# A change to a kernel

A Trainium2 kernel in Tile. Each change is traced through the code before it is run; then its result is given, and at the end why.

## The inputs

From the reference program:

~~~python
D_MODEL = 1024
BATCH = 1
SEQ = 512
DEPTH = 2
GRID_W = 64
CTX_LEN = 256
SSD_HEADS = 16
SSD_HEAD_DIM = 64
SSD_INNER = SSD_HEADS * SSD_HEAD_DIM
SSD_GROUPS = 2
SSD_STATE = 128
SSD_CONV = 5
SSD_CHUNK = 128
SSD_XBC = SSD_INNER + 2 * SSD_GROUPS * SSD_STATE
HG_HEADS = 8
HG_DK = 128
HG_DV = D_MODEL // HG_HEADS
HG_INNER_K = HG_HEADS * HG_DK
HG_INNER_V = HG_HEADS * HG_DV
HG_CHUNK = 64
IN_SIZES = (SSD_INNER, SSD_XBC, 2 * SSD_HEADS, HG_INNER_K, 2 * HG_INNER_K, HG_INNER_V, HG_INNER_V)
IN_TOTAL = sum(IN_SIZES)
MIX_OUT = SSD_INNER + HG_INNER_V
CONF_KERNEL = 31
D_FF = 2816
FFN_CONV = 3
N_EVEN = (DEPTH + 1) // 2
N_ODD = DEPTH // 2
ALPHA = (2 * DEPTH) ** 0.25
BETA = (8 * DEPTH) ** -0.25
EPS = 1e-5
F32 = jnp.float32
kernel_name = 'hybrid_ssd_hgrn2_conformer_dit_trunk'
_first_inputs = setup_inputs
_narrow_inputs = setup_inputs
~~~

The reference program's inputs, by name, type and shape:

~~~text
x: float32 [1, 512, 1024]
c: float32 [1, 1024]
ctx: float32 [1, 256, 1024]
c_ctx: float32 [1024]
ada_w: float32 [2, 1024, 6144]
ada_b: float32 [2, 6144]
post_ln_g: float32 [2, 2, 1024]
post_ln_b: float32 [2, 2, 1024]
mix_w_in: float32 [1, 1024, 7712]
ssd_conv_w: float32 [1, 5, 1536]
ssd_conv_b: float32 [1, 1536]
ssd_dt_bias: float32 [1, 2, 16]
ssd_a_log: float32 [1, 2, 16]
ssd_d: float32 [1, 16]
ssd_norm_w: float32 [1, 1024]
hg_lb_raw: float32 [1, 1024]
hg_norm_w: float32 [1, 1024]
mix_w_out: float32 [1, 2048, 1024]
conf_w1: float32 [1, 1024, 2048]
conf_b1: float32 [1, 2048]
conf_dw_w: float32 [1, 31, 1024]
conf_dw_b: float32 [1, 1024]
conf_ln_g: float32 [1, 1024]
conf_ln_b: float32 [1, 1024]
conf_w2: float32 [1, 1024, 1024]
conf_b2: float32 [1, 1024]
ffn_w_up: float32 [2, 1024, 5632]
ffn_conv_w: float32 [2, 3, 3, 2816]
ffn_conv_b: float32 [2, 2816]
ffn_w_down: float32 [2, 2816, 1024]
~~~

## The kernel

This version passes the check below. Parts that the changes do not touch are left out, as marked.

~~~python
from contextlib import ExitStack, nullcontext
import numpy as np
import concourse.bass as bass
import concourse.tile as tile
from concourse import mybir
F32 = mybir.dt.float32
F32R = mybir.dt.float32r
BF16 = mybir.dt.bfloat16
I32 = mybir.dt.int32
AF = mybir.ActivationFunctionType
ALU = mybir.AluOpType
AX = mybir.AxisListType
PSUM = bass.MemoryType.PSUM
P = 128
D = 1024
KT = D // P
T = 512
TC = 256
NCH = T // P
NCC = TC // P
H = 16
HD = 64
GH = 8
DFF = 2816
FT = DFF // P
DEPTH = 2
GW = 64
GR = T // GW
ALPHA = (2 * DEPTH) ** 0.25
EPS = 1e-5
KC = 31
C_Z = 0
C_XS = 1024
C_B = 2048
C_C = 2304
C_DT = 2560
C_Q = 2592
C_F = 3616
C_V = 5664
C_G = 6688
GRP = 3
NW1, NC1 = 5, 3
TAIL_W, TAIL_D, TAIL_C = (2, 1), (2, 1), (4, 2)
WB, NWB = 4, 6
HALVES = ((0, T // 2), (T // 2, T))
def weight_blocks():
    order = []
    def fm(w, col, kt=KT):
        order.extend((w, k * P, col) for k in range(kt))
    def tm(w, col, n, kt=KT):
        order.extend((w, k * P, col + j * P) for k in range(kt) for j in range(n))
# ... lines 52 to 74 left out
    def rest(w, first, tail, kt):
        for i in range(first, KT):
            fm(w, i * P, kt)
        for i in reversed(range(KT - tail[0], KT - tail[1])):
            fm(w, i * P, kt)
    rest("wout", NW1, TAIL_W, 16)
    def pairs(w, second, n):
        cols = [c for i in range(n) for c in (second + i * P, i * P)]
        order.extend([None] * (-len(order) % WB))
        order.extend((w, k * P, c) for k in range(KT) for c in cols[:GRP])
        for c in cols[GRP:]:
            fm(w, c)
    def ffn(layer):
        pairs(f"up{layer}", DFF, FT)
        rest(f"dn{layer}", 0, TAIL_D, FT)
    ffn(0)
    pairs("cw1", D, KT)
# ... lines 92 to 95 left out
ORDER = weight_blocks()
NWT = (len(ORDER) + WB - 1) // WB
PCOL = {}
def _cols():
    n = 0
    for name, cnt in (
        ("adab", DEPTH * 6 * 8), ("plg", 32), ("plb", 32), ("xcw", 60), ("xcb", 12), ("snw", 8), ("hnw", 8),
        ("cb1", 16), ("cdw", KC * 8), ("cdb", 8), ("clg", 8), ("clb", 8), ("cb2", 8),
        ("fcw", DEPTH * 9 * FT), ("fcb", DEPTH * FT),
    ):
        PCOL[name] = n
        n += cnt
    return n
NPC = _cols()
R_C, R_CC, R_DTB, R_AL, R_D = 0, 1024, 2048, 2080, 2112
NROW = 2128
def ap(t, off, dims):
    a = t[:]
    return bass.AP(tensor=a.tensor, offset=a.offset + off, ap=[list(a.ap[0])] + [list(d) for d in dims])
class Stop(Exception):
    pass
class Net:
    def __init__(self, tc, A, O, dbg=None, upto=None):
        self.tc, self.nc, self.A, self.O = tc, tc.nc, A, O
        self.dbg, self.upto = dbg or {}, upto
        self.es = ExitStack()
        self.stacks = []
        self.wpos = 0
        self.wtiles = []
        self.after = None
    def stack(self):
        s = ExitStack()
        self.stacks.append(s)
        return s
    def pool(self, name, bufs=1, space=None, side=None):
        kw = {"space": space} if space is not None else {}
        if side:
            kw["side"] = side
        return self.tc.tile_pool(name=name, bufs=bufs, reuse_waits="tile", **kw)
    def dump(self, name, t):
        if name in self.dbg:
            self.nc.sync.dma_start(out=self.dbg[name], in_=t)
    LA = NWB - 1
    lo_pool = False
    def _wload(self):
        i = len(self.wtiles)
        nc = self.nc
        raw = self.wraw.tile([P, WB * P], F32, tag="wraw", name=f"wraw{i}")
        nc.sync.dma_start(out=raw, in_=self.A["wst"][i])
        hi = self.whi.tile([P, WB * P], F32R, tag="whi", name=f"whi{i}")
        nc.scalar.copy(hi, raw)
        lo = self.wlo.tile([P, WB * P], F32R, tag="wlo", name=f"wlo{i}")
        eng = nc.gpsimd if self.lo_pool else nc.vector
        eng.tensor_tensor(out=lo, in0=raw, in1=hi.bitcast(F32), op=ALU.subtract)
        self.wtiles.append((hi, lo))
    def wblock(self, expect, n=1):
        while ORDER[self.wpos] is None:
            self.wpos += 1
        p = self.wpos
        assert ORDER[p] == expect, (ORDER[p], expect)
        self.wpos += n
        i, j = divmod(p, WB)
        self.prefetch(i + 1 + self.LA)
        assert j + n <= WB
        hi, lo = self.wtiles[i]
        return hi[:, j * P:(j + n) * P], lo[:, j * P:(j + n) * P]
    def prefetch(self, upto=None):
        if upto is None:
            upto = -(-self.wpos // WB) + NWB
        while len(self.wtiles) < min(NWT, upto):
            self._wload()
    def mm3w(self, ps, w, a, start, stop):
        mm = self.nc.tensor.matmul
        mm(ps, w[0], a[0], start=start, stop=False)
        mm(ps, w[0], a[1], start=False, stop=False)
        mm(ps, w[1], a[0], start=False, stop=stop)
    def mm3a(self, ps, a, w, start, stop):
        mm = self.nc.tensor.matmul
        mm(ps, a[0], w[0], start=start, stop=False)
        mm(ps, a[0], w[1], start=False, stop=False)
        mm(ps, a[1], w[0], start=False, stop=stop)
    def fm(self, pool, w, col, act, kt=KT, tag="mm", n=T, also=None):
        ps = pool.tile([P, n], F32, tag=tag, name="ps")
        ps2 = pool.tile([P, also[1]], F32, tag=tag, name="ps2") if also else None
        blocks = [self.wblock((w, k * P, col)) for k in range(kt)]
        for k in range(kt):
            self.mm3w(ps, blocks[k], act(k), k == 0, k == kt - 1)
        if also:
            for k in range(kt):
                self.mm3w(ps2, blocks[k], also[0](k), k == 0, k == kt - 1)
        return (ps, ps2) if also else ps
    def pc(self, name, i):
        c = PCOL[name] + i
        return self.pcol[:, c:c + 1]
    def rsqrt(self, y, v, tmp, itmp):
        ve = self.nc.vector
        ve.tensor_scalar(out=itmp, in0=v.bitcast(I32), scalar1=1, scalar2=None, op0=ALU.logical_shift_right)
        ve.tensor_scalar(out=y.bitcast(I32), in0=itmp, scalar1=-1.0, scalar2=float(0x5F3759DF), op0=ALU.mult, op1=ALU.add)
        for _ in range(3):
            ve.tensor_tensor(out=tmp, in0=y, in1=y, op=ALU.mult)
            ve.scalar_tensor_tensor(out=tmp, in0=tmp, scalar=-0.5, in1=v, op0=ALU.mult, op1=ALU.mult)
            ve.scalar_tensor_tensor(out=y, in0=tmp, scalar=1.5, in1=y, op0=ALU.add, op1=ALU.mult)
    def ada(self, layer, j, i, cond=None, out=None, raw=None):
        nc = self.nc
        n = layer * 48 + j * 8 + i
        if raw is None:
            raw = self.adap.tile([P, D], F32, tag="ada", name=f"ada{n}")
            nc.sync.dma_start(out=raw, in_=self.A["adaw"][n])
        col = self.mod[:, n:n + 1] if out is None else out
        junk = self.adap.tile([P, D], BF16, tag="junk", name="junk", bufs=1)
        nc.vector.tensor_tensor_reduce(out=junk, in0=raw, in1=self.sc if cond is None else cond, scale=1.0,
                                       scalar=self.pc("adab", n), op0=ALU.mult, op1=ALU.add, accum_out=col)
        return raw
    def ada_some(self, n):
        with self.tc.issue_after(self.after.ins) if self.after is not None else nullcontext():
            for _ in range(n):
                if self.ada_todo:
                    self.ada(*self.ada_todo.pop(0))
    def modc(self, layer, j, i=None):
        b = layer * 48 + j * 8
        return self.mod[:, b:b + 8] if i is None else self.mod[:, b + i:b + i + 1]
    def run(self):
        nc, tc, es, A = self.nc, self.tc, self.es, self.A
        with es:
            cst = es.enter_context(self.pool("cst"))
            self.cst = cst
            self.pcol = cst.tile([P, NPC], F32, name="pcol")
            self.mod = cst.tile([P, DEPTH * 48], F32, name="mod")
            self.tri = cst.tile([P, 5 * P], F32, name="tri")
            self.ident = self.tri[:, 0:P]
            self.le, self.ge, self.gt, self.lt = (self.tri[:, (1 + i) * P:(2 + i) * P] for i in range(4))
            self.ones = cst.tile([P, P], F32, name="ones")
            self.sc = cst.tile([P, D], F32, name="sc")
            self.tb2 = cst.tile([P, 8], F32, name="tb2")
            nc.sync.dma_start(out=self.sc, in_=bass.AP(tensor=A["rows"].tensor, offset=R_C, ap=[[0, P], [1, D]]))
            na = DEPTH * 48
            nc.sync.dma_start(out=self.pcol[:, 0:na], in_=A["pcol"][:, 0:na])
            nc.gpsimd.memset(self.ones, 1.0)
# ... lines 234 to 244 left out
    def stop(self, name):
        if self.upto == name:
            raise Stop
    def modulated(self, x, s1, sh, hi, lo, tmp):
        nc = self.nc
        nc.scalar.activation(out=hi, in_=x, func=AF.Identity, bias=sh, scale=s1)
        nc.vector.tensor_scalar(out=tmp, in0=x, scalar1=s1, scalar2=sh, op0=ALU.mult, op1=ALU.add)
        nc.vector.tensor_tensor(out=lo, in0=tmp, in1=hi.bitcast(F32), op=ALU.subtract)
    def conv5(self, ps, n, ci, tmps, out=None):
        nc = self.nc
        acc = tmps.tile([P, n], F32, tag=f"cacc{n}", name="cacc")
        nc.scalar.activation(out=acc, in_=ps, func=AF.Identity, bias=self.pc("xcb", ci), scale=self.pc("xcw", 2 * 12 + ci))
        for tap in (0, 1, 3, 4):
            d = tap - 2
            t0, t1 = max(0, -d), n - max(0, d)
            nc.vector.scalar_tensor_tensor(out=acc[:, t0:t1], in0=ps[:, t0 + d:t1 + d], scalar=self.pc("xcw", tap * 12 + ci),
                                           in1=acc[:, t0:t1], op0=ALU.mult, op1=ALU.add)
        out = acc if out is None else out
        nc.scalar.activation(out=out, in_=acc, func=AF.Silu)
        return out
    def to_tokens(self, src, dst, n, mi):
        nc = self.nc
        pt = mi.tile([P, n, P], F32, tag="mi", name="pt")
        for c in range(n):
            nc.tensor.transpose(pt[:, c, :], src[:, c * P:(c + 1) * P], self.ident)
        nc.scalar.copy(dst, pt)
    def mixer(self):
# ... lines 272 to 274 left out
        hhi = h0.tile([P, KT, T], F32R, name="hhi")
        hlo = h0.tile([P, KT, T], F32R, name="hlo")
        bc = mx.enter_context(self.pool("bc"))
        y = bc.tile([P, NCH, D], F32, name="y")
        gq = self.stack()
        hc = gq.enter_context(self.pool("hc"))
        chi = hc.tile([P, KT, TC], F32R, name="chi")
        clo = hc.tile([P, KT, TC], F32R, name="clo")
        act = lambda k: (hhi[:, k, :], hlo[:, k, :])
        actc = (lambda k: (chi[:, k, :], clo[:, k, :]), TC)
        acth = lambda k, c: ((hhi[:, k, c * P:(c + 1) * P], hlo[:, k, c * P:(c + 1) * P]) if c < NCH else
                             (chi[:, k, (c - NCH) * P:(c - NCH + 1) * P], clo[:, k, (c - NCH) * P:(c - NCH + 1) * P]))
        qs = hc.tile([P, 2, T], F32, name="qs")
        rows = hc.tile([P, NROW - R_DTB], F32, name="rows")
        ss = self.stack()
        sz = ss.enter_context(self.pool("sz")).tile([P, NCH, D], F32, name="sz")
        bp = ss.enter_context(self.pool("bp"))
        bfm = bp.tile([P, 2, T], F32, name="bfm")
        cfm = bp.tile([P, 2, T], F32, name="cfm")
        btok = bp.tile([P, 2, NCH + NCC, P], F32, name="btok")
        smod = self.cst.tile([P, 24], F32, name="smod")
        modx = self.cst.tile([P, 16], F32, name="modx")
        st = self.stack()
        tmps = st.enter_context(self.pool("st", 2))
        KEEP = 4
        self.adap = st.enter_context(self.pool("adap", 2 * KEEP + 2))
        raws = {}
        self.lo_pool = True
        with self.pool("pst", 1, PSUM) as pst:
            pcc = self.stack()
            scp = pcc.enter_context(self.pool("psc", 1, PSUM)).tile([P, D], F32, name="scp")
            scc = tmps.tile([P, D], F32, name="scc", bufs=1)
            nc.scalar.activation(out=self.sc, in_=self.sc, func=AF.Silu)
            nc.scalar.copy(scp, self.sc)
            qq = pst.tile([P, 2, T], F32, tag="qq", name="qq")
            banks = [pst.tile([P, T], F32, name=f"b{m}") for m in range(4)] + [qq[:, m, :] for m in range(2)]
            cols = (C_C, C_C + P, C_B, C_B + P, C_Q, C_Q + P)
            for k in range(KT):
                raws[k] = self.ada(0, 1, k, scp), self.ada(0, 0, k, scp)
                xk = tmps.tile([P, T], F32, tag="xk", name="xk", bufs=3)
                dma = nc.sync.dma_start(out=xk, in_=A["xT"][k])
                nc.vector.tensor_scalar_add(smod[:, k:k + 1], self.modc(0, 1, k), 1.0)
                tmp = tmps.tile([P, T], F32, tag="htmp", name="htmp")
# ... lines 318 to 320 left out
            with self.tc.issue_after(dma.ins):
                nc.sync.dma_start(out=self.pcol[:, DEPTH * 48:], in_=A["pcol"][:, DEPTH * 48:])
                nc.sync.dma_start(out=scc, in_=bass.AP(tensor=A["rows"].tensor, offset=R_CC, ap=[[0, P], [1, D]]))
                nc.sync.dma_start(out=self.tri, in_=A["tri"])
# ... lines 325 to 334 left out
            sccp = pst.tile([P, D], F32, tag="qq", name="sccp")
            nc.scalar.activation(out=sccp, in_=scc, func=AF.Silu)
            scc = sccp
            for k in reversed(range(KT)):
                kept = raws[k] if k >= KT - KEEP else (None, None)
                self.ada(0, 1, k, scc, modx[:, 8 + k:9 + k], kept[0])
                self.ada(0, 0, k, scc, modx[:, k:k + 1], kept[1])
                xk = tmps.tile([P, TC], F32, tag="xk", name="xk", bufs=3)
                nc.sync.dma_start(out=xk, in_=A["ctxT"][k])
                nc.vector.tensor_scalar_add(smod[:, 8 + k:9 + k], modx[:, 8 + k:9 + k], 1.0)
                tmp = tmps.tile([P, TC], F32, tag="htmp", name="htmp")
# ... lines 346 to 365 left out
        for g in range(2):
            ps = mm.tile([P, TC], F32, tag="mm", name="ps")
# ... lines 368 to 371 left out
        for g in range(2):
# ... lines 373 to 375 left out
            xct = sp.tile([P, NCC, 512], F32, tag="xct", name="xct")
# ... lines 377 to 392 left out
        o = op.tile([P, NCH, D], F32, name="o")
        so = op.tile([P, H // 2 * NCH], F32, name="so")
        gl = self.stack()
        gp = gl.enter_context(self.pool("gla", 1))
        self.msk = gp.tile([P, 7 * P], I32, name="msk")
        nc.sync.dma_start(out=self.msk, in_=A["msk"])
        gd = gl.enter_context(self.pool("gla2", 2))
        self.adap = gl.enter_context(self.pool("adap", 2))
        for hp in range(4):
            v = gd.tile([P, NCH + NCC, 2 * P], F32, tag="v", name="v")
            blocks = [self.wblock(("win", k * P, C_V + hp * 2 * P), 2) for k in range(KT)]
            for c in range(0, NCH + NCC, 2):
                ps = mm.tile([P, 2, 2 * P], F32, tag="mm", name="psv")
# ... lines 406 to 412 left out
        for q in range(2):
            sg = gd.tile([P, NCH, 2 * P], F32, tag="vf"[q], name="sg")
# ... lines 415 to 422 left out
    def dt_stage(self, act, actc, sp, sx, mm, mi, rows):
        nc = self.nc
        NC6 = NCH + NCC
        wd = sx.tile([P, KT, 32], F32, name="wd")
        nc.gpsimd.dma_start(out=wd, in_=self.A["wdt"])
        wh = sx.tile([P, KT, 32], F32R, name="wh")
        wl = sx.tile([P, KT, 32], F32R, name="wl")
        nc.scalar.copy(wh, wd)
        nc.vector.tensor_tensor(out=wl, in0=wd, in1=wh.bitcast(F32), op=ALU.subtract)
        dfm = sx.tile([32, T + TC], F32, name="dfm")
        for a_, n, off in ((act, T, 0), (actc[0], TC, T)):
            ps = mm.tile([P, n], F32, tag="mm", name="ps")
# ... lines 435 to 437 left out
        pt = mi.tile([P, NC6, 32], F32, tag="mi", name="ptd")
        for c in range(NC6):
            nc.tensor.transpose(pt[:, c, :], dfm[:, c * P:(c + 1) * P], self.ident[:32, :32])
        x = sx.tile([P, NC6, 32], F32, name="dtx")
        nc.vector.tensor_tensor(out=x, in0=pt, in1=ap(rows, 0, [[0, NC6], [1, 32]]), op=ALU.add)
        e = sx.tile([P, NC6, 32], F32, name="dte")
        z = sx.tile([P, NC6, 32], F32, name="dtz")
        pw = sx.tile([P, NC6, 32], F32, name="dtp")
# ... lines 446 to 456 left out
        dt = sp.tile([P, NC6, 2, H], F32, name="dt")
        nc.vector.scalar_tensor_tensor(out=dt[:].rearrange("p c d h -> p c (d h)"), in0=pw, scalar=2.0, in1=x, op0=ALU.mult, op1=ALU.add)
        ea = sx.tile([P, 32], F32, name="ea")
        nc.scalar.activation(out=ea, in_=rows[:, R_AL - R_DTB:R_AL - R_DTB + 32], func=AF.Exp)
        a = sp.tile([P, NC6, 2, H], F32, name="a")
# ... lines 462 to 464 left out
        p1 = mi.tile([P, 4, NC6, H], F32, tag="mi", name="p1")
        p2 = mi.tile([P, 2, NC6, H], F32, tag="mi", name="p2")
# ... lines 467 to 471 left out
        ef = sp.tile([P, 4, NC6, H], F32, name="ef")
        dtot = sp.tile([P, 2, NC6, H], F32, name="dtot")
        nc.scalar.activation(out=ef, in_=p1, func=AF.Exp)
        nc.scalar.activation(out=dtot, in_=p2, func=AF.Exp)
        wdec = sp.tile([P, 2, NC6, H], F32, name="wdec")
# ... lines 477 to 481 left out
    def zproj(self, i, sz, acth, pool, tag, col=C_Z, dst=None):
        blocks = [self.wblock(("win", k * P, col + i * 2 * P), 2) for k in range(KT)]
        dst = i if dst is None else dst
        for c in range(0, NCH, 2):
            ps = pool.tile([P, 2, 2 * P], F32, tag=tag, name="psz")
            for j in range(2):
                for k in range(KT):
                    self.mm3a(ps[:, j, :], acth(k, c + j), blocks[k], k == 0, k == KT - 1)
            self.nc.scalar.activation(out=sz[:, c:c + 2, dst * 2 * P:(dst + 1) * 2 * P], in_=ps, func=AF.Silu)
    def rstd(self, pool, ssq, n, cnt):
        v, r, t = (pool.tile([P, n], F32, tag=f"{x}{n}", name=x) for x in ("v", "r", "t"))
        it = pool.tile([P, n], I32, tag=f"i{n}", name="it")
        self.nc.vector.tensor_scalar(out=v, in0=ssq, scalar1=1.0 / cnt, scalar2=EPS, op0=ALU.mult, op1=ALU.add)
        self.rsqrt(r, v, t, it)
        return r
    def ssd(self, g, y, xct, bfm, cfm, btok, dts, rows, sz, sp, tmps, lv, mi):
        nc = self.nc
        dt, a, ef, dtot, wdec = dts
        NC6 = NCH + NCC
        ch = lambda t, d, c: t[:, d, c, g * GH:(g + 1) * GH]
        heads = lambda t: t.rearrange("p (h d) -> p h d", h=GH)
        def bch(t, n):
            return bass.AP(tensor=t.tensor, offset=t.offset, ap=[list(t.ap[0]), [1, t.shape[1]], [0, n]])
        def weigh(c, d):
            src = y[:, c, g * 512:(g + 1) * 512] if c < NCH else xct[:, c - NCH, :]
            xd = tmps.tile([P, 512], F32, tag="xd", name="xd")
            nc.vector.tensor_tensor(out=heads(xd[:]), in0=heads(src), in1=bch(ch(wdec, d, c), HD), op=ALU.mult)
            return xd
        def carry(new, old, u, d, c):
            tmp = tmps.tile([P, 512], F32, tag="ctmp", name="ctmp", bufs=1)
            nc.vector.tensor_tensor(out=heads(tmp[:]), in0=heads(old), in1=bch(ch(dtot, d, c), HD), op=ALU.mult)
            nc.vector.tensor_tensor(out=new, in0=tmp, in1=u, op=ALU.add)
        sb = sp.tile([P, NCH, 512], F32, tag="sb", name="sb")
        sf = tmps.tile([P, 512], F32, tag="sf", name="sf")
        for d, dst in ((0, sf[:]), (1, sb[:, NCH - 1, :])):
            u = mi.tile([P, 512], F32, tag="mi", name="u0")
# ... lines 518 to 521 left out
        for c in range(NCH - 1, 0, -1):
            u = mi.tile([P, 512], F32, tag="mi", name="u")
            nc.tensor.matmul(u, btok[:, g, c, :], weigh(c, 1), start=True, stop=True)
            carry(sb[:, c - 1, :], sb[:, c, :], u, 1, c)
        pcb = lv.tile([P, NCH, P], F32, tag="lv", name="pcb")
        for c in range(NCH):
            nc.tensor.matmul(pcb[:, c, :], bfm[:, g, c * P:(c + 1) * P], cfm[:, g, c * P:(c + 1) * P], start=True, stop=True)
        cbm = sp.tile([P, 2, NCH, P], F32, tag="cbm", name="cbm")
# ... lines 530 to 532 left out
        ssq = tmps.tile([P, NCH], F32, tag="ssq", name="ssq")
        for c in range(NCH):
            yp = mi.tile([P, 512], F32, tag="mi", name="yp")
            for hq in range(2):
                h0 = g * GH + hq * 4
                r = tmps.tile([P, 2, 4, P], F32, tag="r", name="r", bufs=1)
                seg = lv.tile([P, 4, P], F32, tag="lv", name="seg")
# ... lines 540 to 544 left out
                e = tmps.tile([P, 4, P], F32, tag="e", name="e")
                nc.scalar.activation(out=e, in_=seg, func=AF.Exp)
                w = tmps.tile([P, 4, P], F32, tag="w", name="w")
# ... lines 548 to 552 left out
                for j in range(4):
                    hh = hq * 4 + j
                    nc.tensor.matmul(yp[:, hh * HD:(hh + 1) * HD], e[:, j, :], y[:, c, (g * GH + hh) * HD:(g * GH + hh + 1) * HD], start=True, stop=True)
            xd = weigh(c, 0) if c < NCH - 1 else None
            offs = []
            for d in range(2):
                po = mi.tile([P, 512], F32, tag="mi", name="po")
                nc.tensor.matmul(po, cfm[:, g, c * P:(c + 1) * P], sf if d == 0 else sb[:, c, :], start=True, stop=True)
                t = tmps.tile([P, 512], F32, tag="yo", name="yo")
                nc.vector.tensor_tensor(out=heads(t[:]), in0=heads(po[:]), in1=bch(ch(ef, d, c), HD), op=ALU.mult)
# ... lines 563 to 571 left out
            if xd is not None:
                u = mi.tile([P, 512], F32, tag="mi", name="u")
                nc.tensor.matmul(u, btok[:, g, c, :], xd, start=True, stop=True)
                sf2 = tmps.tile([P, 512], F32, tag="sf", name="sf")
# ... lines 576 to 581 left out
    def gla(self, h, v, act, actc, qs, o, so, gp, gd, mm, lv, mi):
        nc = self.nc
        TT = nc.vector.tensor_tensor
        f = gd.tile([P, 2, T], F32, tag="f", name="f")
        kq = gd.tile([P, 4, T], F32, tag="kq", name="kq")
        fc = gd.tile([P, 2, TC], F32, tag="fc", name="fc", bufs=1)
        kc = gd.tile([P, 2, TC], F32, tag="kc", name="kc", bufs=1)
# ... lines 589 to 599 left out
        while m < TC:
# ... lines 601 to 603 left out
            if n > 2:
                t2 = gp.tile([P, 2, n // 2], F32, tag=f"tc{n}", name="tc")
                TT(out=t2, in0=t[:, :, 0::2], in1=t[:, :, 1::2], op=ALU.mult)
                t = t2
            n //= 2
            m *= 2
        s = gp.tile([P, 2, NCH, P], F32, tag="s", name="s")
        pk = mi.tile([P, 2 * NCC, P], F32, tag="mi", name="pk")
        for d in range(2):
            for c in range(NCC):
                nc.tensor.transpose(pk[:, d * NCC + c, :], kc[:, d, c * P:(c + 1) * P], self.ident)
        kt = gp.tile([P, 2 * NCC, P], F32, tag="kt", name="ktc", bufs=2)
        nc.scalar.copy(kt, pk)
        pu = mi.tile([P, 2, P], F32, tag="mi", name="pu")
        for d in range(2):
            for c in range(NCC):
                nc.tensor.matmul(pu[:, d, :], kt[:, d * NCC + c, :], v[:, NCH + c, :], start=c == 0, stop=c == NCC - 1)
            nc.scalar.copy(s[:, d, 0 if d == 0 else NCH - 1, :], pu[:, d, :])
        p = gd.tile([P, NCH, P], F32, tag="p", name="p")
        kd = gp.tile([P, T], F32, tag="kg", name="kd", bufs=2)
        TT(out=kd, in0=kq[:, 0, :], in1=kq[:, 1, :], op=ALU.add)
        ps = lv.tile([P, NCH, P], F32, tag="lv", name="lev")
        for c in range(NCH):
            nc.tensor.matmul(ps[:, c, :], kd[:, c * P:(c + 1) * P], q[:, c * P:(c + 1) * P], start=True, stop=True)
        nc.scalar.copy(p, ps)
        TT(out=kq[:, 2, :], in0=f[:, 1, :], in1=q, op=ALU.mult)
        TT(out=kq[:, 3, :], in0=f[:, 0, :], in1=q, op=ALU.mult)
        t, n, m, lev = f, T, 1, 0
        while m < P:
            nb = T // (2 * m)
            kg = gp.tile([P, T], F32, tag="kg", name="kg", bufs=2)
            nc.scalar.copy(ap(kg, 0, [[2 * m, nb], [m, 2], [1, m]]), ap(kq, 0, [[2 * m, nb], [T + m, 2], [1, m]]))
            ps = lv.tile([P, NCH, P], F32, tag="lv", name="lev")
            for c in range(NCH):
                nc.tensor.matmul(ps[:, c, :], kg[:, c * P:(c + 1) * P],
                                 ap(kq, 2 * T + c * P, [[2 * m, P // (2 * m)], [T + m, 2], [1, m]]), start=True, stop=True)
            nc.vector.copy_predicated(p, ap(self.msk, lev * P, [[0, NCH], [1, P]]), ps)
            kap = ap(kq, 0, [[T + m, 2], [2 * m, nb], [1, m]])
            TT(out=kap, in0=kap, in1=ap(t, 1, [[n - 1, 2], [2, nb], [0, m]]), op=ALU.mult)
            qb = ap(kq, 2 * T, [[2 * m, nb], [1, m]])
            TT(out=qb, in0=qb, in1=ap(t, n + 1, [[2, nb], [0, m]]), op=ALU.mult)
            qf = ap(kq, 3 * T + m, [[2 * m, nb], [1, m]])
            TT(out=qf, in0=qf, in1=ap(t, 0, [[2, nb], [0, m]]), op=ALU.mult)
            t2 = gp.tile([P, 2, n // 2], F32, tag=f"t{n}", name="t")
            self.after = TT(out=t2, in0=t[:, :, 0::2], in1=t[:, :, 1::2], op=ALU.mult)
            if lev < self.ADA_HEAD:
                self.ada_some(1)
            t, n, m, lev = t2, n // 2, m * 2, lev + 1
        for d in range(2):
            cs = list(range(NCH - 1)) if d == 0 else list(range(NCH - 1, 0, -1))
            pk = mi.tile([P, NCH, P], F32, tag="mi", name="pk")
            kt = gp.tile([P, NCH, P], F32, tag="kt", name="kt", bufs=2)
            for c in cs:
                nc.tensor.transpose(pk[:, c, :], kq[:, d, c * P:(c + 1) * P], self.ident)
            lo = min(cs)
            nc.scalar.copy(kt[:, lo:lo + NCH - 1, :], pk[:, lo:lo + NCH - 1, :])
            pu = mi.tile([P, NCH, P], F32, tag="mi", name="pu")
            for c in cs:
                nc.tensor.matmul(pu[:, c, :], kt[:, c, :], v[:, c, :], start=True, stop=True)
            for c in cs:
                nc.vector.scalar_tensor_tensor(out=s[:, d, c + 1 if d == 0 else c - 1, :], in0=s[:, d, c, :], scalar=t[:, d, c:c + 1],
                                               in1=pu[:, c, :], op0=ALU.mult, op1=ALU.add)
        po = mi.tile([P, NCH, P], F32, tag="mi", name="po")
        for c in range(NCH):
            tok = slice(c * P, (c + 1) * P)
            nc.tensor.matmul(po[:, c, :], p[:, c, :], v[:, c, :], start=True, stop=False)
            nc.tensor.matmul(po[:, c, :], kq[:, 3, tok], s[:, 0, c, :], start=False, stop=False)
            nc.tensor.matmul(po[:, c, :], kq[:, 2, tok], s[:, 1, c, :], start=False, stop=True)
        nc.scalar.copy(o[:, :, h * P:(h + 1) * P], po)
        for c in range(NCH):
            nc.scalar.activation(out=po[:, c, :], in_=po[:, c, :], func=AF.Square, accum_out=so[:, h * NCH + c:h * NCH + c + 1])
    ADA_HEAD, ADA_DOWN = 5, 6
    def gate(self, o, sg, r, h, n):
        for i in range(n):
            for src in (ap(r, (h + i) % 4 * NCH, [[1, NCH], [0, P]]), sg[:, :, i * P:(i + 1) * P]):
                oh = o[:, :, (h + i) * P:(h + i + 1) * P]
                self.nc.vector.tensor_tensor(out=oh, in0=oh, in1=src, op=ALU.mult)
    def merge(self, mx, ox, y, o, so, acth):
        nc = self.nc
        TT = nc.vector.tensor_tensor
        op = self.stack()
        mp = op.enter_context(self.pool("mop"))
        ohi = mp.tile([P, 16, T], F32R, name="ohi")
        olo = mp.tile([P, 16, T], F32R, name="olo")
        ps_ = self.stack()
        tm = ps_.enter_context(self.pool("mtmp", 2))
        mm = ps_.enter_context(self.pool("mm", 5, PSUM))
        mi = ps_.enter_context(self.pool("mi", 3, PSUM))
        def proj(base, half):
            bk = [mm.tile([P, 512], F32, tag="mm", name="psz") for _ in range(NCH)]
            for k in range(KT):
                w = self.wblock(("win", k * P, base + half * 512), 4)
                for c in range(NCH):
                    self.mm3a(bk[c], acth(k, c), w, k == 0, k == KT - 1)
            return bk
        def emit(src, wname, half, off):
            for i in range(4):
                pt = mi.tile([P, NCH, P], F32, tag="mi", name="pt")
                for c in range(NCH):
                    nc.tensor.transpose(pt[:, c, :], src[:, c, half * 512 + i * P:half * 512 + (i + 1) * P], self.ident)
                col = self.pc(wname, half * 4 + i)
                n = off + half * 4 + i
                nc.scalar.activation(out=ohi[:, n, :], in_=pt[:].rearrange("p c t -> p (c t)"), func=AF.Identity, scale=col)
                nc.vector.scalar_tensor_tensor(out=olo[:, n, :], in0=pt[:].rearrange("p c t -> p (c t)"), scalar=col,
                                               in1=ohi[:, n, :].bitcast(F32), op0=ALU.mult, op1=ALU.subtract)
        for half in range(2):
            emit(y, "snw", half, 0)
        emit(o, "hnw", 0, 8)
        r = self.rstd(tm, so[:, 4 * NCH:], 4 * NCH, P)
        sg = tm.tile([P, NCH, 512], F32, name="sg", bufs=1)
        for c, ps in enumerate(proj(C_G, 1)):
            nc.scalar.activation(out=sg[:, c, :], in_=ps, func=AF.Silu)
        self.gate(o, sg, r, 4, 4)
        emit(o, "hnw", 1, 8)
        self.dump("mo", ohi.bitcast(F32))
        ps_.close()
        self.stop("merge")
        ox.close()
        es = self.es
        self.x = es.enter_context(self.pool("x", side="right")).tile([P, KT, T], F32, name="x")
        self.work = es.enter_context(self.pool("work", 4, side="right"))
        self.mm = es.enter_context(self.pool("mm", 5, PSUM))
        self.lnps = es.enter_context(self.pool("lnps", 1, PSUM))
        for k in range(KT):
            nc.sync.dma_start(out=self.x[:, k, :], in_=self.A["xT"][k])
            nc.scalar.mul(self.x[:, k, :], self.x[:, k, :], ALPHA)
        self.lo_pool = True
        ln = self.ln_start()
        bk = [self.mm.tile([P, T], F32, tag="mm", name="psg") for _ in range(NW1)]
        for k in range(16):
            for i in range(NW1):
                self.mm3w(bk[i], self.wblock(("wout", k * P, i * P)), (ohi[:, k, :], olo[:, k, :]), k == 0, k == 15)
        for i in range(NW1):
            self.ln_add(ln, i, self.residual(bk[i], 0, 2, i))
        self.project(ln, "wout", lambda k: (ohi[:, k, :], olo[:, k, :]), 16, 0, 2, TAIL_W, first=NW1)
        op.close()
        mx.close()
        self.adap = es.enter_context(self.pool("adap", 2, side="right"))
        self.post(ln, 0, 0)
    def project(self, ln, w, act, kt, layer, j, tail, then=None, first=0):
        tail, keep = tail
        for i in range(first, KT - tail):
            ps = self.fm(self.mm, w, i * P, act, kt=kt)
            self.ln_add(ln, i, self.residual(ps, layer, j, i))
            if then:
                then(i)
        last = range(KT - tail, KT)
        kept = {}
        ln.append([])
        for t0, t1 in HALVES:
            for i in last:
                ps = self.mm.tile([P, t1 - t0], F32, tag="mm", name="psh")
                blocks = kept.get(i) or [self.wblock((w, k * P, i * P)) for k in range(kt)]
                if i >= KT - keep:
                    kept[i] = blocks
                for k in range(kt):
                    self.mm3w(ps, blocks[k], [a[:, t0:t1] for a in act(k)], k == 0, k == kt - 1)
                self.ln_add(ln, i, self.residual(ps, layer, j, i, t0, t1), t0, t1)
            ln[3].append(self.ln_stats(ln, t0, t1))
            last = last[::-1]
    def residual(self, ps, layer, j, i, t0=0, t1=T):
        r = self.x[:, i, t0:t1]
        self.after = self.nc.vector.scalar_tensor_tensor(out=r, in0=ps, scalar=self.modc(layer, j, i), in1=r, op0=ALU.mult, op1=ALU.add)
        return self.x[:, i, :]
    def ln_start(self):
        a1 = self.work.tile([P, T], F32, tag="a1", name="a1", bufs=1)
        a2 = self.work.tile([P, T], F32, tag="a2", name="a2", bufs=1)
        return [a1, a2, {}]
    def ln_add(self, ln, i, r, t0=0, t1=T, eng=None):
        nc = self.nc
        eng = eng or nc.vector
        a1, a2, rs = ln[:3]
        first = i == 0
        if t0 == 0:
            rs[i] = r
        r = r[:, t0:t1]
        if first:
            nc.scalar.activation(out=a2[:, t0:t1], in_=r, func=AF.Square)
            return
        sq = self.work.tile([P, t1 - t0], F32, tag="t", name="sq")
        nc.scalar.activation(out=sq, in_=r, func=AF.Square)
        eng.tensor_tensor(out=a1[:, t0:t1], in0=(rs[0] if i == 1 else a1)[:, t0:t1], in1=r, op=ALU.add)
        eng.tensor_tensor(out=a2[:, t0:t1], in0=a2[:, t0:t1], in1=sq, op=ALU.add)
    def ln_stats(self, ln, t0, t1):
        nc = self.nc
        a1, a2, rs = ln[:3]
        n = (t1 - t0) // P
        sm = self.lnps.tile([P, 2 * n], F32, tag="sm", name="sm")
        for j, a in enumerate((a1, a2)):
            for c in range(n):
                nc.tensor.matmul(sm[:, j * n + c:j * n + c + 1], a[:, t0 + c * P:t0 + (c + 1) * P], self.ones[:, 0:1], start=True, stop=True)
        sw = lambda name, w, dt=F32: self.work.tile([P, w], dt, tag=f"{name}{w}", name=name, bufs=2)
        st, v, r, tmp, it = sw("st", 2 * n), sw("v", n), sw("rs", n), sw("vt", n), sw("vi", n, I32)
        nc.vector.tensor_scalar_mul(st, sm, 1.0 / D)
        mu = st[:, 0:n]
        nc.vector.tensor_tensor(out=tmp, in0=mu, in1=mu, op=ALU.mult)
        nc.vector.scalar_tensor_tensor(out=v, in0=st[:, n:], scalar=EPS, in1=tmp, op0=ALU.add, op1=ALU.subtract)
        pb = self.lnps.tile([P, 2, t1 - t0], F32, tag="pb", name="pb", bufs=2 if n < NCH else 1)
        for c in range(n):
# ... lines 803 to 807 left out
    def ln_normed(self, ln, pb, i, t0, t1, pool):
        n = pool.tile([P, t1 - t0], F32, tag="t", name="n")
        self.nc.vector.tensor_tensor(out=n, in0=ln[2][i][:, t0:t1], in1=pb[:, 0, :], op=ALU.subtract)
        self.nc.vector.tensor_tensor(out=n, in0=n, in1=pb[:, 1, :], op=ALU.mult)
        return n
    def group(self, w, cols):
        pss = [self.mm.tile([P, T], F32, tag="mm", name="psg") for _ in cols]
        blocks = [[self.wblock((w, k * P, c)) for c in cols] for k in range(KT)]
        for t0, t1 in HALVES:
            for k in range(KT):
                a = [x[:, t0:t1] for x in self.act(k)]
                for ps, b in zip(pss, blocks[k]):
                    self.mm3w(ps[:, t0:t1], b, a, k == 0, k == KT - 1)
        return pss
    def split(self, x, hi, lo):
        nc = self.nc
        nc.scalar.copy(hi, x)
        return nc.vector.tensor_tensor(out=lo, in0=x, in1=hi.bitcast(F32), op=ALU.subtract)
    def post(self, ln, layer, which):
        nc = self.nc
        V = nc.vector
        b = (layer * 2 + which) * 8
        pg, pb = (self.pcol[:, PCOL[n] + b:PCOL[n] + b + 8] for n in ("plg", "plb"))
        last = layer == DEPTH - 1 and which == 1
        if not last:
            nl = layer + which
            sh, sc = (self.modc(nl, j) for j in ((3, 4) if which == 0 else (0, 1)))
            cg, cb, ag, ab = (self.work.tile([P, 8], F32, tag=n, name=n, bufs=1) for n in ("cg", "cb", "ag", "ab"))
            V.scalar_tensor_tensor(out=cg, in0=sc, scalar=1.0, in1=pg, op0=ALU.add, op1=ALU.mult)
            V.scalar_tensor_tensor(out=cb, in0=sc, scalar=1.0, in1=pb, op0=ALU.add, op1=ALU.mult)
            V.tensor_tensor(out=cb, in0=cb, in1=sh, op=ALU.add)
            V.tensor_scalar_mul(ag, pg, ALPHA)
            V.tensor_scalar_mul(ab, pb, ALPHA)
            if which == 1:
                V.tensor_tensor(out=self.tb2, in0=self.pcol[:, PCOL["cb2"]:PCOL["cb2"] + 8], in1=self.modc(nl, 2), op=ALU.mult)
                V.tensor_tensor(out=ab, in0=ab, in1=self.tb2, op=ALU.add)
            self.hx = self.stack()
            hp = self.hx.enter_context(self.pool("h1"))
            hhi = hp.tile([P, KT, T], F32R, name="h1hi")
            hlo = hp.tile([P, KT, T], F32R, name="h1lo")
            self.act = lambda k: (hhi[:, k, :], hlo[:, k, :])
            h32 = self.mm.tile([P, 2, T // 2], F32, tag="mm", name="h32")
        self.prefetch()
        if last:
            op = self.es.enter_context(self.pool("out", 8))
        for (t0, t1), p in zip(HALVES, ln[3]):
            for i in range(KT):
                if last:
                    n = self.ln_normed(ln, p, i, t0, t1, op)
                    nc.scalar.activation(out=n, in_=n, func=AF.Identity, scale=pg[:, i:i + 1], bias=pb[:, i:i + 1])
                    nc.sync.dma_start(out=self.O["out"][i][:, t0:t1], in_=n)
                    continue
                n = self.x[:, i, t0:t1]
                V.tensor_tensor(out=n, in0=n, in1=p[:, 0, :], op=ALU.subtract)
                V.tensor_tensor(out=n, in0=n, in1=p[:, 1, :], op=ALU.mult)
                h = hhi[:, i, t0:t1]
                nc.scalar.activation(out=h, in_=n, func=AF.Identity, scale=cg[:, i:i + 1], bias=cb[:, i:i + 1])
                if i % 2 and t0:
                    V.tensor_scalar(out=h32[:, i % 2, :], in0=n, scalar1=cg[:, i:i + 1], scalar2=cb[:, i:i + 1], op0=ALU.mult, op1=ALU.add)
                else:
                    nc.scalar.activation(out=h32[:, i % 2, :], in_=n, func=AF.Identity, scale=cg[:, i:i + 1], bias=cb[:, i:i + 1])
                self.after = V.tensor_tensor(out=hlo[:, i, t0:t1], in0=h32[:, i % 2, :], in1=h.bitcast(F32), op=ALU.subtract)
        if not last:
            self.rest = (ag, ab)
        self.dump(f"x{layer}{which}", self.x)
    def next_x(self, n):
        ag, ab = self.rest
        for i in range(n * KT // 4, (n + 1) * KT // 4):
            self.nc.scalar.activation(out=self.x[:, i, :], in_=self.x[:, i, :], func=AF.Identity, scale=ag[:, i:i + 1], bias=ab[:, i:i + 1])
    def ffn(self, layer):
        nc = self.nc
        fx = self.stack()
        gp = fx.enter_context(self.pool("g"))
        ghi = gp.tile([P, FT, T], F32R, name="ghi")
        glo = gp.tile([P, FT, T], F32R, name="glo")
        grid = lambda t: t[:].rearrange("p (r c) -> p r c", r=GR)
        cols = [c for i in range(FT) for c in (DFF + i * P, i * P)]
        ready = self.group(f"up{layer}", cols[:GRP])
        nxt = lambda c: ready.pop(0) if ready else self.fm(self.mm, f"up{layer}", c, self.act)
        for i in range(FT):
            pg = nxt(DFF + i * P)
            pv = nxt(i * P)
            acc = self.work.tile([P, T], F32, tag="t", name="acc")
            wcol = lambda dy, dx: self.pc("fcw", (layer * 9 + dy * 3 + dx) * FT + i)
            nc.scalar.activation(out=acc, in_=pg, func=AF.Identity, scale=wcol(1, 1), bias=self.pc("fcb", layer * FT + i))
            for dy in range(3):
                for dx in range(3):
                    if dy == dx == 1:
                        continue
                    r0, r1 = max(0, 1 - dy), GR - max(0, dy - 1)
                    c0, c1 = max(0, 1 - dx), GW - max(0, dx - 1)
                    o = grid(acc)[:, r0:r1, c0:c1]
                    nc.vector.scalar_tensor_tensor(out=o, in0=grid(pg)[:, r0 + dy - 1:r1 + dy - 1, c0 + dx - 1:c1 + dx - 1],
                                                   scalar=wcol(dy, dx), in1=o, op0=ALU.mult, op1=ALU.add)
            nc.scalar.activation(out=acc, in_=acc, func=AF.Gelu)
            nc.vector.tensor_tensor(out=acc, in0=acc, in1=pv, op=ALU.mult)
            self.after = self.split(acc, ghi[:, i, :], glo[:, i, :])
            if 1 <= i <= 4:
                self.next_x(i - 1)
            if layer == DEPTH - 1:
                self.ada_some(1)
        ln = self.ln_start()
        self.project(ln, f"dn{layer}", lambda k: (ghi[:, k, :], glo[:, k, :]), FT, layer, 5, TAIL_D, lambda i: self.ada_some(0 if layer else self.ADA_DOWN))
        fx.close()
        self.hx.close()
        self.post(ln, layer, 1)
        self.stop(f"ffn{layer}")
    def conformer(self):
        nc = self.nc
        PAD = 16
        cx = self.stack()
        cp = cx.enter_context(self.pool("cf"))
        ct = cx.enter_context(self.pool("cft", 2))
        cdw = self.pcol[:, PCOL["cdw"]:PCOL["cdw"] + KC * 8]
        whi = cp.tile([P, KC * 8], F32R, name="cwhi")
        wlo = cp.tile([P, KC * 8], F32R, name="cwlo")
        self.split(cdw, whi, wlo)
        cr = cp.tile([P, KT, T], F32, name="cr")
        ln = self.ln_start()
        warm = cp.tile([P, 1], F32, name="warm")
        cols = [c for i in range(KT) for c in (D + i * P, i * P)]
        ready = self.group("cw1", cols[:GRP])
        nxt = lambda c: ready.pop(0) if ready else self.fm(self.mm, "cw1", c, self.act)
        pbs = []
        for ip in range(0, KT, 2):
            us = []
            for i in (ip, ip + 1):
                pg = nxt(D + i * P)
                pa = nxt(i * P)
                sg = self.work.tile([P, T], F32, tag="t", name="sg")
                nc.scalar.activation(out=sg, in_=pg, func=AF.Sigmoid, bias=self.pc("cb1", 8 + i))
                if ip < KT - 2:
                    u = self.lnps.tile([P, T], F32, tag="pb", name="u", bufs=2)
                else:
                    u = ct.tile([P, T], F32, tag="u", name="u")
                nc.vector.scalar_tensor_tensor(out=u, in0=pa, scalar=self.pc("cb1", i), in1=sg, op0=ALU.add, op1=ALU.mult)
                uhi = ct.tile([P, T + 2 * PAD], F32R, tag="uhi", name="uhi", bufs=4)
                ulo = ct.tile([P, T + 2 * PAD], F32R, tag="ulo", name="ulo", bufs=4)
                for t in (uhi, ulo):
                    nc.gpsimd.memset(t[:, 0:PAD].bitcast(F32), 0.0)
                    nc.gpsimd.memset(t[:, PAD + T:].bitcast(F32), 0.0)
                self.split(u, uhi[:, PAD:PAD + T], ulo[:, PAD:PAD + T])
                us.append((u, uhi, ulo))
            self.next_x(ip // 2)
            pet = self.PE_TAPS[ip // 2]
            mid = KC // 2
            pcs = [self.mm.tile([P, T], F32, tag="mm", name="pc") for _ in us]
            for i, (u, _, _) in zip((ip, ip + 1), us):
                nc.scalar.activation(out=cr[:, i, :], in_=u, func=AF.Identity, scale=self.pc("cdw", mid * 8 + i), bias=self.pc("cdb", i))
            last = ip == KT - 2
            if last:
                nc.scalar.activation(out=warm, in_=self.ones[:, 0:1], func=AF.Silu)
            for i, pc, (u, uhi, ulo) in zip((ip, ip + 1), pcs, us):
                for n, tap in enumerate(pet):
                    wc = slice(tap * 8 + i, tap * 8 + i + 1)
                    dhi = ct.tile([P, P], F32R, tag="dhi", name="dhi", bufs=4)
                    dlo = ct.tile([P, P], F32R, tag="dlo", name="dlo", bufs=4)
                    nc.scalar.mul(dhi, self.ident, whi[:, wc].bitcast(F32))
                    nc.scalar.mul(dlo, self.ident, wlo[:, wc].bitcast(F32))
                    s = slice(PAD + tap - mid, PAD + tap - mid + T)
                    self.mm3w(pc, (dhi, dlo), (uhi[:, s], ulo[:, s]), n == 0, n == len(pet) - 1)
            for h0, h1 in HALVES if last else ((0, T),):
                for tap in range(KC):
                    if tap in pet or tap == mid:
                        continue
                    d = tap - mid
                    t0, t1 = max(h0, -d), min(h1, T - d)
                    for (u, _, _), i in zip(us, (ip, ip + 1)):
                        acc = cr[:, i, :]
                        nc.vector.scalar_tensor_tensor(out=acc[:, t0:t1], in0=u[:, t0 + d:t1 + d], scalar=self.pc("cdw", tap * 8 + i),
                                                       in1=acc[:, t0:t1], op0=ALU.mult, op1=ALU.add)
                for pc, i in zip(pcs, (ip, ip + 1)):
                    nc.vector.tensor_tensor(out=cr[:, i, h0:h1], in0=cr[:, i, h0:h1], in1=pc[:, h0:h1], op=ALU.add)
                for i in (ip, ip + 1):
                    self.ln_add(ln, i, cr[:, i, :], h0, h1, eng=nc.vector if last else nc.gpsimd)
                if last:
                    pbs.append(self.ln_stats(ln, h0, h1))
        shi = cp.tile([P, KT, T], F32R, name="shi")
        slo = cp.tile([P, KT, T], F32R, name="slo")
        self.prefetch()
        for (t0, t1), p in zip(HALVES, pbs):
            for k in range(KT):
                n = self.ln_normed(ln, p, k, t0, t1, self.work)
                nc.scalar.activation(out=n, in_=n, func=AF.Silu, scale=self.pc("clg", k), bias=self.pc("clb", k))
                self.split(n, shi[:, k, t0:t1], slo[:, k, t0:t1])
        self.act = lambda k: (shi[:, k, :], slo[:, k, :])
        bk = self.group("cw2", [i * P for i in range(NC1)])
        ln = self.ln_start()
        for i in range(NC1):
            self.ln_add(ln, i, self.residual(bk[i], 1, 2, i))
        self.project(ln, "cw2", self.act, KT, 1, 2, TAIL_C, first=NC1)
        cx.close()
        self.hx.close()
        self.post(ln, 1, 0)
        self.stop("conf")
    PE_TAPS = tuple(tuple(t for t in range(n) if t != KC // 2) for n in (10, 10, 12, 17))
def build(tc, A, O, dbg=None, upto=None):
    Net(tc, A, O, dbg, upto).run()
def layout(inp):
    f = {k: np.asarray(v) for k, v in inp.items()}
    mats = {"win": f["mix_w_in"][0], "wout": f["mix_w_out"][0], "cw1": f["conf_w1"][0], "cw2": f["conf_w2"][0]}
    for l in range(DEPTH):
        mats[f"up{l}"] = f["ffn_w_up"][l]
        mats[f"dn{l}"] = f["ffn_w_down"][l]
    wst = np.zeros((NWT, P, WB * P), np.float32)
    for n, (w, r, c) in ((n, b) for n, b in enumerate(ORDER) if b):
        i, j = divmod(n, WB)
        wst[i, :, j * P:(j + 1) * P] = mats[w][r:r + P, c:c + P]
    out = {"wst": wst}
    out["adaw"] = np.ascontiguousarray(f["ada_w"].transpose(0, 2, 1)).reshape(DEPTH * 48, P, D)
    out["xT"] = np.ascontiguousarray(f["x"][0].T).reshape(KT, P, T)
    out["ctxT"] = np.ascontiguousarray(f["ctx"][0].T).reshape(KT, P, TC)
    out["wdt"] = np.ascontiguousarray(mats["win"][:, C_DT:C_DT + 32].reshape(KT, P, 32).transpose(1, 0, 2))
    col = lambda v: v.reshape(-1, P).T
    parts = [
        col(f["ada_b"]), col(f["post_ln_g"]), col(f["post_ln_b"]), col(f["ssd_conv_w"][0]), col(f["ssd_conv_b"][0]),
# ... lines 1024 to 1033 left out
def kernel(**inputs):
    import concourse.bacc as bacc
    from concourse.bass_utils import run_bass_kernel_spmd
    arrays = layout(inputs)
    nc = bacc.Bacc("TRN2", target_bir_lowering=False, num_devices=1)
    A = {k: nc.dram_tensor(k, v.shape, mybir.dt.from_np(v.dtype), kind="ExternalInput").ap() for k, v in arrays.items()}
    O = {"out": nc.dram_tensor("out", (KT, P, T), F32, kind="ExternalOutput").ap()}
    with tile.TileContext(nc) as tc:
        build(tc, A, O)
    res = run_bass_kernel_spmd(nc, [arrays], core_ids=[0])
    out = np.asarray(res.results[0]["out"])
    return np.ascontiguousarray(out.reshape(D, T).T)[None]
~~~

## The check

Each version is built for the chip and then run in the instruction-level simulator with its race detector on. The run must end, and the outputs must be finite and agree with the reference within bounds. A version can fail by a data race, a semaphore race, a deadlock, NaN or inf, wrong values, a read of memory that it has not written, or a refusal by the build. The simulator fills memory that was never written with NaN and refuses most reads of bytes that still belong to an earlier tile. Tile gives a tile its slot at its first write; tiles of one tag take their slots in the order in which the code first writes them, while other ready work may be reordered; a deadlock over slots is found when the kernel is built.

## Change 1, to the kernel above

~~~diff
--- before.py
+++ after.py
@@ -672,7 +672,7 @@
         nc.scalar.copy(o[:, :, h * P:(h + 1) * P], po)
         for c in range(NCH):
             nc.scalar.activation(out=po[:, c, :], in_=po[:, c, :], func=AF.Square, accum_out=so[:, h * NCH + c:h * NCH + c + 1])
-    ADA_HEAD, ADA_DOWN = 5, 6
+    ADA_HEAD, ADA_DOWN = 7, 3
     def gate(self, o, sg, r, h, n):
         for i in range(n):
             for src in (ap(r, (h + i) % 4 * NCH, [[1, NCH], [0, P]]), sg[:, :, i * P:(i + 1) * P]):
@@ -907,7 +907,7 @@
             if layer == DEPTH - 1:
                 self.ada_some(1)
         ln = self.ln_start()
-        self.project(ln, f"dn{layer}", lambda k: (ghi[:, k, :], glo[:, k, :]), FT, layer, 5, TAIL_D, lambda i: self.ada_some(0 if layer else self.ADA_DOWN))
+        self.project(ln, f"dn{layer}", lambda k: (ghi[:, k, :], glo[:, k, :]), FT, layer, 5, TAIL_D, lambda i: self.ada_some(0 if layer or i > 3 else self.ADA_DOWN))
         fx.close()
         self.hx.close()
         self.post(ln, layer, 1)
~~~

### Trace

1. The diff, hunk by hunk.
   - Hunk 1: `ADA_HEAD, ADA_DOWN = 5, 6` becomes `7, 3`. It alters how often `gla` calls `ada_some(1)`, and so the traffic in the "ada" and "junk" tags of `adap` and the time at which columns of `self.mod` are written.
   - Hunk 2: the callback in `ffn` becomes `self.ada_some(0 if layer or i > 3 else self.ADA_DOWN)`. The down projection of layer 0 now issues modulation columns only for i up to 3. No shape, bank or pool size changes.

2. Hunk 1, levels. `while m < P` starts at m=1 and doubles through 64, so lev takes 0..6. `if lev < self.ADA_HEAD` was true for lev 0..4, five pops per head. It is now true for all seven. At lev 6, n = 512/64 = 8, t2 is `[P, 2, 4]`, and `self.after = TT(...)` was just issued, so `issue_after` has a real instruction. Over 8 heads the pops go from 40 to 56.

3. Slots in the head phase. Is the ring safe with two more calls per head? `self.adap = gl.enter_context(self.pool("adap", 2))` gives "ada" two slots. Each `ada` DMAs into raw and reads it in one vector instruction. "junk" has one slot, written by that same vector queue. No raw is held across calls here, so each slot is released by its own reduce. The extra NoSync edge points backward to an instruction already issued on the vector queue. That closes the deadlock suspicion.

4. Hunk 2, trips. `for i in range(first, KT - tail)` with first=0, `TAIL_D = (2, 1)` gives i = 0..5. Before: 6 trips of 6, or 36 pops. After: i = 0, 1, 2, 3 give 3 each, i = 4, 5 give 0, so 12 pops. The parse is `0 if (layer or i > 3) else ADA_DOWN`, so layer 1 still gets 0. `issue_after` is entered even with n=0, which traces nothing.

5. Total supply and demand. `mod` has DEPTH * 48 = 96 columns. The mixer start writes layer 0, j=0 and j=1, which is 16 columns, directly with `self.ada(0, 1, k, scp)` and `self.ada(0, 0, k, scp)`. Eighty remain. The line that fills `ada_todo` is left out, so its order is not known. The printed pops before were 40 + 36 + up to 22 in `ffn(1)`; now 56 + 12 + up to 22 = 90. The total still covers 80, but each column must also precede its reader.

6. Deadlines. `post(ln, 0, 0)` and the merge residual need layer 0 j=2,3,4: 24 columns, with 56 popped. `ffn(0)` residuals need j=5, making 32. `post(ln, 0, 1)` reads `modc(1, 0)`, `modc(1, 1)` and `modc(1, 2)`, making 56 by then, with 68 popped. The conformer's `residual(..., 1, 2, i)` reads the same j=2. All fit if the list follows use order.

7. The next deadline is `self.post(ln, 1, 0)` at the end of `conformer`. There which=0 gives nl=1, and `sh, sc = (self.modc(nl, j) for j in (3, 4))` reads 16 further columns: 56 + 16 = 72. Who pops between `ffn(0)` and that read? `conformer` is printed whole and has no `ada_some`; its `project(ln, "cw2", ...)` passes no `then`. `ffn` pops in its loop only `if layer == DEPTH - 1`, which is after this read.

8. Counts at that point: 40 + 36 = 76 ≥ 72 in the former version, so it met the deadline and left 4 for `ffn(1)`. Now 56 + 12 = 68 < 72. Whatever the list's order, 68 pops cannot cover 72 needed columns, so at least four are missing. In order of use they are among layer 1's j=3 and j=4 columns. Four pops in place of three over four trips would have given exactly 72.

9. Could hidden code pop more? Parts of `mixer` and `gla` are left out and might call `ada_some`. The former values 5 and 6 are tight (5 pops per trip would give 70), which suits a schedule with no other source, but does not prove it.

10. Effect. `V.scalar_tensor_tensor(out=cg, in0=sc, scalar=1.0, in1=pg, ...)` reads all eight scale columns. Program order places the `ffn(1)` writes after this read, so Tile orders them as write after read; there is no race. `mod` is a tile of "cst" made at the start, partly written, so its unwritten columns hold the NaN fill rather than another tile's bytes. `cg` and `cb` become NaN for those features, then `hhi`, `hlo` and every `up1` matmul.

11. Ranking. The slot and edge changes close. The shortfall of four columns at `post(ln, 1, 0)` holds on every schedule, unless an omitted line pops more. The forecast is NaN from the unfilled columns; a report as an unwritten read is the second reading.

Verdict before the run: it produces NaN or inf (chance of passing: 14 in 100).

### Result

The version read memory that it had not written, or went out of bounds.

~~~text
RuntimeError: Attempt to read data for sbuf tensor mod_59 (id: 7) accessed memory that's partially uninitialized
~~~

## Trying a fix

Steps 7 and 8 found this fault. The message's `mod_59` is `self.mod`, read partly unfilled: 56 + 12 = 68 pops precede `self.post(ln, 1, 0)`, which needs 72. Five per trip over the four trips restores the former 76.

~~~diff
--- before.py
+++ after.py
@@ -673,5 +673,5 @@
         for c in range(NCH):
             nc.scalar.activation(out=po[:, c, :], in_=po[:, c, :], func=AF.Square, accum_out=so[:, h * NCH + c:h * NCH + c + 1])
-    ADA_HEAD, ADA_DOWN = 7, 3
+    ADA_HEAD, ADA_DOWN = 7, 5
     def gate(self, o, sg, r, h, n):
         for i in range(n):
~~~

Seven levels over 8 heads give 56 pops and four trips of five give 20, so 76 columns are issued before the later posts, exactly as before the change. No printed deadline then has fewer columns, whatever the order of the list, and `ffn(1)` takes the rest. Two slots of "ada" serve five calls as they served six. The remaining risk is a fault of the seven-level head phase that this one hid; it looks small. Chance of passing: 93 in 100.

The patched version passed the check.

The run confirms that five pops per trip suffice with the seven-level heads; the patched version was not run on a chip. The patch cures the fault: the missing columns are now written before they are read. It keeps `ADA_HEAD` at 7 and the `i > 3` cut, but gives up part of the lighter down projection, 20 pops in place of 12. Dropping `i > 3` at three per trip would give 18, another place to mend.

## Why change 1 failed

The deciding rule is that a column of `mod` must be written before its read in program order. It comes from the code and the check, and waits cannot supply a write that the code issues only later. Before the change, 5 × 8 + 6 × 6 pops covered the deadline with four to spare.

A chip would be harmed (not run): the unfilled columns would be leftover SBUF bytes, since the code orders their writes after the read.

The trace in hindsight. The cause was right, but the predicted outcome was not: NaN was forecast, and the simulator refused the read, which step 11 kept only as "the second reading". Step 8 decided it.

Step 10 is false where it says "`cg` and `cb` become NaN": the run stopped on reading partly unwritten `mod`, so no NaN spread was reached.

Steps 5, 6 and 9 touch left-out lines, which fill `ada_todo` and might pop more. The result supports the count without such pops: hidden code did not supply the missing columns. The message names `mod` but not the reading instruction; that the reader is `post(ln, 1, 0)` follows from the count, with the order of the left-out list taken as the order of use. The patched version passed with seven levels kept, so the check shows no second fault behind this one.

To carry over. When a change moves or thins out calls that fill a shared table piecemeal, count the cumulative writes before each read deadline, not only the total; a read of unwritten bytes is reported at the read itself here.
